# A change to a kernel

A Trainium2 kernel in raw Bass. Each change is traced through the code before it is run; then its result is given, and at the end why.

## The inputs

From the reference program:

~~~python
D_MODEL = 1024
BATCH = 1
SEQ = 512
DEPTH = 2
DEC_BATCH = 8
DEC_SEQ = 1
PAST_LEN = 1024
PAGE_SIZE = 128
N_MIXERS = 2
N_CONV_LAYERS = (DEPTH + 1) // 2
N_ATTN_LAYERS = DEPTH // 2
SC_WIDTH = 3
GROUPS = ((128, 1), (512, 4), (2048, 16))
N_GROUPS = len(GROUPS)
H_SLOT = 8
HEAD_DIM = 64
ATTN_WIDTH = H_SLOT * HEAD_DIM
QKV_WIDTH = N_GROUPS * 3 * ATTN_WIDTH
N_BUCKETS = 32
MAX_DISTANCE = 2048
QB = 128
D_FF = 2816
FFN_CONV_WIDTH = 3
EPS = 1e-6
SCALE = HEAD_DIM ** -0.5
NEG = -1e30
kernel_name = 'hybrid_shortconv_dilated_swa_convffn_step'
_drawn_inputs = setup_inputs
def setup_inputs(seed: int = 0) -> dict:
    key = jax.random.key(seed)
    ks = jax.random.split(key, 24)
    def nrm(k, shape, scale):
        return scale * jax.random.normal(k, shape, jnp.float32)
    buf = [min(win, PAST_LEN) for win, _ in GROUPS]
    return {
        'x_prompt': nrm(ks[0], (BATCH, SEQ, D_MODEL), 1.0),
        'x_sample': nrm(ks[1], (DEC_BATCH, DEC_SEQ, D_MODEL), 1.0),
        'state_sc_conv': nrm(ks[2], (N_CONV_LAYERS, DEC_BATCH, SC_WIDTH - 1, D_MODEL), 1.0),
        'cache_kv_d1': nrm(ks[3], (N_ATTN_LAYERS, DEC_BATCH, buf[0], 2, H_SLOT, HEAD_DIM), 1.0),
        'cache_kv_d4': nrm(ks[4], (N_ATTN_LAYERS, DEC_BATCH, buf[1], 2, H_SLOT, HEAD_DIM), 1.0),
        'cache_kv_d16': nrm(ks[5], (N_ATTN_LAYERS, DEC_BATCH, buf[2], 2, H_SLOT, HEAD_DIM), 1.0),
        'state_ffn_conv': nrm(ks[6], (DEPTH, DEC_BATCH, FFN_CONV_WIDTH - 1, D_FF), 1.0),
        'norm_mix': 1.0 + nrm(ks[7], (DEPTH, D_MODEL), 0.02),
        'norm_ffn': 1.0 + nrm(ks[8], (DEPTH, D_MODEL), 0.02),
        'sc_w_in': nrm(ks[9], (N_CONV_LAYERS, D_MODEL, 3 * D_MODEL), D_MODEL ** -0.5),
        'sc_conv_w': nrm(ks[10], (N_CONV_LAYERS, SC_WIDTH, D_MODEL), SC_WIDTH ** -0.5),
        'sc_w_out': nrm(ks[11], (N_CONV_LAYERS, D_MODEL, D_MODEL), D_MODEL ** -0.5),
        'attn_w_qkv': nrm(ks[12], (N_ATTN_LAYERS, D_MODEL, QKV_WIDTH), D_MODEL ** -0.5),
        'attn_q_norm': 1.0 + nrm(ks[13], (N_ATTN_LAYERS, HEAD_DIM), 0.02),
        'attn_k_norm': 1.0 + nrm(ks[14], (N_ATTN_LAYERS, HEAD_DIM), 0.02),
        'attn_w_out': nrm(ks[15], (N_ATTN_LAYERS, ATTN_WIDTH, D_MODEL), ATTN_WIDTH ** -0.5),
        'rel_bias': nrm(ks[16], (N_BUCKETS, N_GROUPS * H_SLOT), 0.5),
        'ffn_w_gate': nrm(ks[17], (DEPTH, D_MODEL, D_FF), D_MODEL ** -0.5),
        'ffn_w_up': nrm(ks[18], (DEPTH, D_MODEL, D_FF), D_MODEL ** -0.5),
        'ffn_conv_w': nrm(ks[19], (DEPTH, FFN_CONV_WIDTH, D_FF), FFN_CONV_WIDTH ** -0.5),
        'ffn_conv_b': nrm(ks[20], (DEPTH, D_FF), 0.02),
        'ffn_w_down': nrm(ks[21], (DEPTH, D_FF, D_MODEL), D_FF ** -0.5),
    }
def setup_inputs(seed=0):
    import zlib
    import numpy as np
    out = dict(_drawn_inputs(seed))
    spreads = {}
    factors = {'attn_q_norm': 8.0, 'attn_k_norm': 4.128, 'ffn_conv_b': 5.049}
    for name, (base, spread) in spreads.items():
        noise = np.random.default_rng([zlib.crc32(name.encode()), seed]).standard_normal(out[name].shape)
        drawn = base * np.exp(spread * noise) if base else spread * noise
        out[name] = __import__('jax').numpy.asarray(drawn.astype(out[name].dtype))
    for name, factor in factors.items():
        out[name] = (out[name] * factor).astype(out[name].dtype)
    return out
~~~

## The kernel

This version passes the check below. Parts that the changes do not touch are left out, as marked.

~~~python
import math
from contextlib import ExitStack
import numpy as np
import concourse.bass as bass
from concourse import mybir
F32 = mybir.dt.float32
F32R = mybir.dt.float32r
ALU = mybir.AluOpType
ACT = mybir.ActivationFunctionType
AX_X = mybir.AxisListType.X
P = 128
D = 1024
DK = D // P
SEQ = 512
NS = 8
HALF = 260
HP = SEQ // 2
# ... lines 18 to 35 left out
BIG = 3.0e38
EPS = 1e-6
SCALE = DH ** -0.5
NCLS = 4
CW = SEQ + 2 + 3 * NS
CO = CW - 2
# ... lines 42 to 45 left out
PC_MIX, PC_FFN, PC_SCW = 0, 2 * DK, 4 * DK
PC_L = (7 * DK, 7 * DK + 4 * FK)
NPC = 7 * DK + 8 * FK
# ... lines 49 to 54 left out
def bias_onehot():
    t = np.zeros((NB + 1, VW), np.float32)
    for g, off, n, top in ((0, 0, V0, SEQ - 1), (1, V0, 256, P - 1), (2, V0 + 256, 256, P - 1)):
        step = (1, 1, NCLS)[g]
# ... lines 59 to 91 left out
        self.eng, self.sem, self.base = eng, sem, 0
# ... lines 93 to 102 left out
def build(nc, x_prompt, x_sample, state_sc, cache1, cache4, cache16, state_ffn, norm_mix, norm_ffn, sc_w_in,
# ... lines 104 to 112 left out
    with ExitStack() as ctx:
        def sb(name, shape, dt=F32):
            return ctx.enter_context(nc.sbuf_tensor(name, shape, dt))
        def sem(name):
            return ctx.enter_context(nc.semaphore(name))
        x = sb("x", [P, DK, 2, HALF])
        with ExitStack() as same:
            hh = same.enter_context(nc.sbuf_tensor("hh", [P, DK, 2, HALF], F32R))
            hl = same.enter_context(nc.sbuf_tensor("hl", [P, DK, 2, HALF], F32R))
        held = sb("held", [P, 2 * DK * 2 * HALF])
        r = sb("r", [P, 2, HALF])
        ssq = sb("ssq", [P, 2, HALF])
        wraw = sb("wraw", [P, 4, DK, P])
        wh = [sb(f"wh{s}", [P, DK, P], F32R) for s in range(2)]
        wl = [sb(f"wl{s}", [P, DK, P], F32R) for s in range(2)]
        u = sb("u", [P, CW])
        cv = sb("cv", [P, CO])
        sv = sb("sv", [P, CO])
        sq = sv[:, 0:2 * HALF].rearrange("p (h n) -> p h n", h=2)
        y32 = sb("y32", [P, 2, HALF])
        t1 = sb("t1", [P, 2, HALF])
        params = sb("params", [P, NPC])
# ... lines 135 to 138 left out
        ident = sb("ident", [P, P])
# ... lines 140 to 143 left out
        ACTB = 2 * FK * 2 * HALF
        with ExitStack() as same:
            yh_r = same.enter_context(nc.sbuf_tensor("yh", [P, FK, 2, HALF], F32R))[:]
            yl_r = same.enter_context(nc.sbuf_tensor("yl", [P, FK, 2, HALF], F32R))[:]
# ... lines 148 to 150 left out
        pos = [NYT * 2 * HALF]
        def attn(cols):
            o = pos[0]
            if o < FK * 2 * HALF < o + cols:
                o = (FK + NYT) * 2 * HALF
# ... lines 156 to 158 left out
        TT = SEQ + NS
# ... lines 160 to 163 left out
        pt_g0 = [attn(SEQ) for _ in range(2)]
        pos[0] = (FK + NYT) * 2 * HALF
        kv_tok = attn(2 * NG * 4 * 2 * P).rearrange("p (u g t k d) -> p u g t k d", u=2, g=NG, t=4, k=2)
        tb = attn(2 * TBW).rearrange("p (j n) -> p j n", j=2)
        lg = [attn(6 * P) for _ in range(2)]
        pt_g12 = newh_tok[:]
        o32 = t1
        skv = sb("skv", [P, 3, NS, P])
        samp = sb("samp", [P, 3 * NG, NS])
        row_q = sb("row_q", [NG * NS, P])
        row_kv = sb("row_kv", [2 * NG * NS, P])
        rb = sb("rb", [NB + 1, NG * H])
        acc = ctx.enter_context(nc.psum_tensor("acc", [P, 2, 2, 512], F32))
        M = ctx.enter_context(nc.psum_tensor("M", [P, 2, 512], F32))
        N = ctx.enter_context(nc.psum_tensor("N", [P, 2, 512], F32))
        chunk_loaded = [sem(f"chunk_loaded{s}") for s in range(4)]
        hi_done = sem("hi_done")
        split_done = sem("split_done")
        chunk_used = sem("chunk_used")
        acc_free = sem("acc_free")
# ... lines 184 to 189 stand in the diff
        xs_arrived = sem("xs_arrived")
        gain_rows_in = sem("gain_rows_in")
        rows_in = sem("rows_in")
        gains_in = sem("gains_in")
        rb_in = sem("rb_in")
        pool_set = sem("pool_set")
        setup_t = sem("setup_t")
        params_ready = sem("params_ready")
        gain_ready = sem("gain_ready")
        xt_ready = sem("xt_ready")
        x_ready = sem("x_ready")
        h_ready = sem("h_ready")
        sq_ready = sem("sq_ready")
        hl_ready = sem("hl_ready")
        ssq_ready = sem("ssq_ready")
        ms_ready = sem("ms_ready")
# ... lines 206 to 278 left out
        S_IN, S_OUT, S_GU0, S_DN0, S_QKV, S_WO, S_GU1, S_DN1 = stages
# ... lines 280 to 286 left out
        SLOT = NS * P
        def free_slot(i):
            o = 6 * P + i * SLOT
            return held[:, o:o + SLOT].rearrange("p (b d) -> p b d", b=NS)
# ... lines 291 to 296 left out
        W = 2 * NS
        sl, lt = u[0:W, 2:2 + NSC], u[:, 2 + NSC:2 + NSC + NG * W].rearrange("p (g m) -> p g m", g=NG)
        se, pts = cv[0:W, 0:NSC], cv[:, NSC:NSC + NG * W].rearrange("p (g m) -> p g m", g=NG)
        hots = y32[0:NB].rearrange("p h n -> p (h n)")[:, 0:NSC + 2]
        rbs = newh[0:NB, 0:NG * NP_ * W].rearrange("p (g q b h) -> p g q b h", g=NG, q=NP_, b=NS)
        B0, B1 = acc[:, 1, 0], acc[:, 1, 1]
        OUT = slice(2 * P, 3 * P)
        wo_h = yh_r[:, NYT:NYT + 2].rearrange("p f h n -> p (f h n)")[:, 0:DK * P].rearrange("p (m n) -> p m n", m=DK)
        wo_l = yl_r[:, NYT:NYT + 2].rearrange("p f h n -> p (f h n)")[:, 0:DK * P].rearrange("p (m n) -> p m n", m=DK)
        o = (NYT + 2) * 2 * HALF
        wo_raw = big[:, o:o + DK * P].rearrange("p (m n) -> p m n", m=DK)
        xin = big[:, 0:4 * D].rearrange("p (t n) -> p t n", t=4)
        xs_in = big[0:NS, 4 * D:5 * D]
        mix_rows = big[0:2 * DK, 10 * D:10 * D + P]
        rows = big[:, 5 * D:5 * D + 10 * P].rearrange("p (t n) -> p t n", t=10)
        hotb = big[0:NB + 1, 5 * D + 10 * P:5 * D + 10 * P + VW]
        vec_sb_t = big[0:H, 8 * D:8 * D + VW]
        ytok = big[:, 0:4 * D].rearrange("p (s n) -> p s n", s=4)
        xs_c = big[:, 4 * D:4 * D + DK * NS].rearrange("p (k n) -> p k n", k=DK)
# ... lines 316 to 321 stand in the diff
        @block.sync
        def _(sp):
            def load(st, it, c, w, k0, k1, col):
                g = st.chunk(it, c)
                sp.wait_ge(split_done, g + 1)
                sp.dma_start(wraw[:, c % 4, 0:k1 - k0, :], w[:, k0:k1, bass.ds(col, P)]) \
                    .then_inc(chunk_loaded[c % 4], 16)
            w = kmajor(sc_w_in[0])
            def load_in(it, c):
                load(S_IN, it, c, w, 0, DK, it * (4 * P) + (c % 3) * D + (c // 3) * P)
            x_tok = x_prompt[0].rearrange("(t p) n -> p t n", p=P)
            for i in range(4):
                s = slice(i * D // 4, (i + 1) * D // 4)
                sp.dma_start(xin[:, :, s], x_tok[:, :, s]).then_inc(x_in[i], 16)
                if i == 0:
# ... lines 337 to 460 left out
            for cc in range(9 * NP_):
# ... lines 462 to 471 left out
                if c == 8:
                    if p == 0:
                        sp.wait_ge(tab_out, 48)
                        sp.wait_ge(chunk_used, S_QKV.chunk0 + 1)
# ... lines 476 to 486 left out
            sp.wait_ge(chunk_used, S_QKV.chunk0 + 9 * NP_)
# ... lines 488 to 516 left out
        def _(pool):
            pool.memset(ident[:], 0.0).then_inc(pool_set, 1)
            pool.memset(rms_ones[:], 1.0 / D).then_inc(pool_set, 1)
            pool.memset(head_ones[:], 0.0).then_inc(pool_set, 1)
            pool.wait_ge(pool_set, 3)
            pool.affine_select(out=ident[:], in_=ident[:], compare_op=ALU.not_equal, fill=1.0, base=0,
                               pattern=[[-1, P]], channel_multiplier=1).then_inc(pool_set, 1)
            for i in range(2):
                pool.wait_ge(pool_set, 4 + i)
                s = slice(i * DH, i * DH + DH)
                pool.memset(head_ones[s, s], 1.0 / DH).then_inc(pool_set, 1)
# ... lines 528 to 531 left out
            with pool.Fori(0, NS) as b:
                n = 0
                for g, rows, pieces, desc in plan:
                    for i in range(pieces):
                        pool.wait_ge(chunk_used, b * 24 + (8 + 5 * n))
# ... lines 537 to 542 left out
            pool.wait_ge(copied, 16 * NS * 5)
# ... lines 544 to 552 left out
        def prompt(a):
            return a[:, :, 0:HP]
        def sample(a):
            return a[:, :, HP:HALF]
# ... lines 557 to 569 left out
        def _(act):
            ch = Chain(act, act_chain)
            act.dma_start(mix_rows, norm_mix.rearrange("l (k p) -> (l k) p", p=P)).then_inc(mix_rows_in, 16)
# ... lines 573 to 577 left out
            def split_hi(st, it, c):
                k = split_tiles(st, it, c)
                act.wait_ge(chunk_loaded[c % 4], st.loads(it, c))
                nc.scalar.activation(wh[c % 2][:, 0:k], wraw[:, c % 4, 0:k], ACT.Copy).then_inc(hi_done, 1)
            def step(st, it, c, last=False):
                g = st.chunk(it, c)
                act.wait_ge(chunk_used, g + 1)
                if last and c >= st.per_body - 2:
                    return
                for di, cc in ahead(st, c):
                    split_hi(st, it + di, cc)
            def gained(norm, m, n):
                act.wait_ge(x_ready, n + 1)
                c = GAIN[norm]
                if norm != 3:
                    act.wait_ge(ssq_ready, n + 1)
                nc.scalar.activation(hh[:, bass.ds(m, 1)], x[:, bass.ds(m, 1)], ACT.Copy,
                                     scale=params[:, bass.ds(m + c, 1)]).then_inc(h_ready, 1)
                if norm == 3:
                    act.wait_ge(ssq_ready, n + 1)
                nc.scalar.activation(sq, x[:, bass.ds(m, 1)].rearrange("p o h n -> p (o h) n"),
                                     ACT.Square).then_inc(sq_ready, 1)
            def rms(norm):
                act.wait_ge(ms_ready, 2 * norm + 2)
                ch.after(nc.scalar.activation(r[:], r[:], ACT.Ln))
                nc.scalar.activation(r[:], r[:], ACT.Exp, scale=-0.5).then_inc(r_ready, 1)
            def conv_act(v, f, hist, keep, nk, wcol, bcol):
                act.wait_ge(conv_done, v + 1)
                act.wait_ge(rows_kept, v + 1)
                ch.after(nc.scalar.activation(u_rows[:, :, 0:2],
                                              hist[:, :, bass.ds(f, 1)].rearrange("p (b w) o -> p b (w o)", w=2),
                                              ACT.Copy))
                act.wait_ge(u_ready, v + 1)
                if bcol is None:
                    nc.scalar.activation(cv[:], u[:, 0:CO], ACT.Copy,
                                         scale=params[:, bass.ds(f + wcol, 1)]).then_inc(c0_ready, 1)
                else:
                    nc.scalar.activation(cv[:], u[:, 0:CO], ACT.Identity, bias=params[:, bass.ds(f + bcol, 1)],
                                         scale=params[:, bass.ds(f + wcol, 1)]).then_inc(c0_ready, 1)
                k = newh[:, 0:18 * nk].rearrange("p (x f) -> p x f", f=nk)[:, :, bass.ds(f, 1)]
                nc.scalar.activation(k[:, 0:16].rearrange("p (b w) o -> p b (w o)", w=2), u_rows[:, :, 1:3], ACT.Copy)
                nc.scalar.activation(k[:, 16:18].rearrange("p w o -> p (w o)"), u[:, SEQ:SEQ + 2],
                                     ACT.Copy).then_inc(rows_kept, 1)
            def y_hi(n, slot):
                act.wait_ge(y_ready, n + 1)
                nc.scalar.activation(yh_r[:, bass.ds(slot, 1)].rearrange("p o h n -> p (o h) n"), y32[:],
# ... lines 624 to 644 stand in the diff
                for c in range(3):
                    if v or c:
                        step(S_IN, it, 3 * j + c)
                if v == 0:
                    act.wait_ge(params_ready, 2)
                conv_act(v, v, hist_sc, newh, DK, PC_SCW, None)
                y_hi(v, v)
            ch.end()
            def ffn(layer, gu, dn, norm, v0, y0, x0, next_norm):
                nc.scalar.preload_act_table(ACT.Silu)
                pc = PC_L[layer]
                def gates(it, opened):
                    ch.begin(it, 2)
                    for i in range(2):
                        f = it * 2 + i
                        if i or not opened:
                            step(gu, it, 2 * i)
                        conv_act(f + v0, f, hist_ffn[:, layer], newh, FK, pc, pc + 3 * FK)
                        act.wait_ge(conv_done, f + (v0 + 2))
                        nc.scalar.activation(sv[:], cv[:], ACT.Silu).then_inc(silu_ready, 1)
                        step(gu, it, 2 * i + 1)
# ... lines 666 to 672 left out
                def down(it, last):
                    for c in range(12):
                        step(dn, it, c, last)
# ... lines 676 to 702 left out
            for c in range(8):
                it = c // 4
                step(S_OUT, it, c % 4)
# ... lines 706 to 722 left out
            def scale_unit(n):
                act.wait_ge(inv_sum, n + 1)
                nc.scalar.activation(lg[1], lg[1], ACT.Copy, scale=small[:, 11:12]).then_inc(p_ready1, 1)
            def pt_copies(n, bank):
                act.wait_ge(pt_ready, 2 * n + 1)
                nc.scalar.activation(pt_g0[0], bank[:, 0, :], ACT.Copy).then_inc(pt_kept, 1)
                act.wait_ge(pt_ready, 2 * n + 2)
                nc.scalar.activation(pt_g12, B1, ACT.Copy).then_inc(pt_kept, 1)
                nc.scalar.activation(pt_g0[1], bank[:, 1, :], ACT.Copy).then_inc(pt_kept, 1)
            def head_rms(q):
# ... lines 733 to 736 left out
                nc.scalar.activation(inv, inv, ACT.Exp, scale=-0.5).then_inc(inv_ready, 1)
            def squares(q):
                act.wait_ge(qk_ready, q + 1)
                nc.scalar.activation(sq, qk_t[:, q % 2, :].rearrange("p (h n) -> p h n", h=2),
                                     ACT.Square).then_inc(qsq_ready, 1)
            def keep_kv(p, g):
# ... lines 743 to 745 left out
                nc.scalar.activation(kv_tok[:, p % 2, g].rearrange("p t k d -> p k t d"),
                                     N[:].rearrange("p k (t d) -> p k t d", t=4), ACT.Copy).then_inc(kv_kept, 1)
            def keep_queries(ps, bank):
# ... lines 749 to 751 left out
                nc.scalar.activation(row_q[:], bank[0:NG * NS, 0:P], ACT.Copy).then_inc(rowq_kept, 1)
            def pair_y(pair):
                act.wait_ge(o_kept, pair * NCLS + NCLS)
                dst = yh_r[:, pair, :, 0:HP]
                nc.scalar.activation(dst, o32[:].rearrange("p h n -> p (h n)")[:, 0:SEQ]
                                     .rearrange("p (h n) -> p h n", h=2), ACT.Copy).then_inc(yh_ready, 1)
# ... lines 758 to 802 left out
            for j in range(NCLS):
# ... lines 804 to 811 left out
                if j == 2:
                    act.wait_ge(wo3_in, 16)
                    nc.scalar.activation(wo_h, wo_raw, ACT.Copy).then_inc(wo3_hi, 1)
            pair_y(p)
            sample_y(p, M[:, 1])
# ... lines 817 to 819 left out
            step(S_GU1, 0, 0)
# ... lines 821 to 824 left out
            for i in (0, 1, 3, 5, None, 7):
                if i is None:
                    act.wait_ge(fin_ts, 1)
                    nc.scalar.activation(ys_tok[:, 0:D // 2], M[0:NS, 0, :], ACT.Copy).then_inc(fin_act, 1)
                else:
                    t, h2 = i % 4, i // 4
                    act.wait_ge(fin_t, i + 1)
                    nc.scalar.activation(ytok[:, t, h2 * D // 2:(h2 + 1) * D // 2], piece_bank(i),
                                         ACT.Copy).then_inc(fin_act, 1)
        @block.vector
        def _(dve):
            V = nc.vector
            ch = Chain(dve, dve_chain)
            def split_lo(st, it, c):
                dve.wait_ge(hi_done, st.chunk(it, c) + 1)
                k = split_tiles(st, it, c)
                V.tensor_tensor(wl[c % 2][:, 0:k], wraw[:, c % 4, 0:k], wh[c % 2][:, 0:k].bitcast(F32),
                                ALU.subtract).then_inc(split_done, 1)
            def splits(st, it, c, last=False):
                if last and c >= st.per_body - 2:
                    return
                for di, cc in ahead(st, c):
                    split_lo(st, it + di, cc)
            def gained(norm, m, n, last=False):
                hm = hh[:, bass.ds(m, 1)].rearrange("p o h n -> p (o h) n").bitcast(F32)
                xm = x[:, bass.ds(m, 1)].rearrange("p o h n -> p (o h) n")
                dve.wait_ge(h_ready, n + 1)
                V.scalar_tensor_tensor(out=hl[:, bass.ds(m, 1)].rearrange("p o h n -> p (o h) n"), in0=xm,
                                       scalar=params[:, bass.ds(m + GAIN[norm], 1)], in1=hm,
                                       op0=ALU.mult, op1=ALU.subtract).then_inc(hl_ready, 1)
                dve.wait_ge(sq_ready, n + 1)
                dve.wait_ge(ssq_ready, n + 1)
                V.tensor_tensor(ssq[:], ssq[:], sq, ALU.add).then_inc(ssq_ready, 1)
            def rms(norm):
                dve.wait_ge(ms_ready, 2 * norm + 1)
                V.tensor_scalar(r[:], N[:, :, 0:HALF], EPS, None, ALU.add).then_inc(ms_ready, 1)
                if norm == 3:
                    splits(S_GU1, 0, 0)
                ch.after(V.memset(ssq[:], 0.0))
                dve.wait_ge(r_ready, norm + 1)
            def residual(st, it, c, par, m, n):
                xm = x[:, bass.ds(m, 1)].rearrange("p o h n -> p (o h) n")
                dve.wait_ge(chunk_used, st.chunk(it, c) + 1)
                V.tensor_tensor(xm, acc[:, par, :, 0:HALF], xm, ALU.add).then_inc(x_ready, 1)
                dve.wait_ge(x_ready, n + 1)
                dve.sem_inc(acc_free, 1)
            def taps(v, f, w1, w2):
                dve.wait_ge(c0_ready, v + 1)
                ch.after(V.scalar_tensor_tensor(out=cv[:], in0=u[:, 1:1 + CO], scalar=params[:, bass.ds(f + w1, 1)],
                                                in1=cv[:], op0=ALU.mult, op1=ALU.add))
                V.scalar_tensor_tensor(out=cv[:], in0=u[:, 2:2 + CO], scalar=params[:, bass.ds(f + w2, 1)],
                                       in1=cv[:], op0=ALU.mult, op1=ALU.add).then_inc(conv_done, 1)
            def y_lo(n, slot):
                dve.wait_ge(yh_ready, n + 1)
                V.tensor_tensor(yl_r[:, bass.ds(slot, 1)].rearrange("p o h n -> p (o h) n"), y32[:],
                                yh[:, bass.ds(slot, 1)].rearrange("p o h n -> p (o h) n"),
                                ALU.subtract).then_inc(yl_ready, 1)
                dve.wait_ge(yl_ready, n + 1)
            V.memset(small[:, 0:1], 0.0).then_inc(split_done, 4)
            V.memset(small[:, 7:8], EPS).then_inc(conv_done, 1)
            V.memset(u[:, 0:2], 0.0).then_inc(rows_kept, 1)
            V.memset(rb[NB:NB + 1, :], 1.0).then_inc(gain_ready, 1)
            V.memset(ssq[:], 0.0).then_inc(ssq_ready, 1)
# ... lines 888 to 919 stand in the diff
                it, j = v // 4, v % 4
                for c, dst in enumerate((bb[:], cc_[:], xx)):
                    k = 3 * j + c
                    dve.wait_ge(chunk_used, S_IN.chunk(it, k) + 1)
                    src = M if v == 0 and c == 2 else acc[:, k % 2]
                    V.tensor_tensor(dst, src[:, :, 0:HALF], r[:], ALU.mult).then_inc(acc_free, 1)
# ... lines 926 to 932 stand in the diff
                        V.tensor_copy(hist_ffn[:, 0].rearrange("p x f -> p (x f)"), N[:, 1, 0:16 * FK]) \
                            .then_inc(params_ready, 1)
                dve.wait_ge(acc_free, S_IN.tile(it, 3 * j + 2) + 3)
                dve.wait_ge(rows_kept, v + 1)
                V.tensor_tensor(u_prompt, prompt(cc_), prompt(xx), ALU.mult)
                V.tensor_tensor(u_new, sample(cc_), sample(xx), ALU.mult).then_inc(u_ready, 1)
                dve.wait_ge(u_ready, v + 1)
                taps(v, v, PC_SCW + DK, PC_SCW + 2 * DK)
                dve.wait_ge(conv_done, v + 2)
                ch.after(V.tensor_tensor(prompt(y32), prompt(bb), conv_prompt(cv), ALU.mult))
                ch.after(V.tensor_tensor(sample(y32), sample(bb), conv_rows(cv), ALU.mult))
# ... lines 944 to 950 stand in the diff
            dve.wait_ge(gains_in, 64)
            V.tensor_scalar(gq[:, 0:1], gq[:, 0:1], SCALE, None, ALU.mult).then_inc(gain_ready, 1)
            def rows_flush(n):
                dve.wait_ge(rows_t, n + 1)
                if n == 0:
                    V.tensor_copy(newh_tok[:, 0:P], N[:, 1, 0:P])
                    V.tensor_copy(newh_tok[0:16, P:2 * P], N[0:16, 1, P:2 * P]).then_inc(rows_tok, 1)
                else:
                    dve.wait_ge(out_done, 16 * (2 if n == 1 else 7 + 2 * NG))
                    nt = 18 * FK // 4
                    V.tensor_copy(newh_tok[0:nt, :], N[0:nt, 1, :]).then_inc(rows_tok, 1)
            for m in range(DK):
                it, c = m // 4, m % 4
                residual(S_OUT, it, c, c % 2, m, m + DK)
                splits(S_OUT, it, c)
                gained(1, m, m + DK)
                if m == 1:
                    rows_flush(0)
                    dve.wait_ge(vec_mm, 1)
                    V.tensor_copy(vec_sb_t[:, 0:1024], M[0:H].rearrange("p h n -> p (h n)"))
                    V.tensor_copy(vec_sb_t[:, 1024:1536], N[0:H, 0, :]).then_inc(vec_sb, 1)
# ... lines 972 to 974 left out
            def ffn(layer, gu, dn, v0, x0, next_norm, rows_n):
                pc = PC_L[layer]
                def gates(it, opened):
                    ch.begin(it, 6)
                    for i in range(2):
                        f = it * 2 + i
                        dve.wait_ge(chunk_used, gu.chunk(it, 2 * i) + 1)
                        dve.wait_ge(rows_kept, f + (v0 + 1))
                        V.tensor_tensor(u_prompt, acc[:, 0, :, 0:HP], prompt(r), ALU.mult)
                        V.tensor_tensor(u_new, acc[:, 0, :, HP:HALF], sample(r), ALU.mult).then_inc(u_ready, 1)
                        dve.wait_ge(u_ready, f + (v0 + 1))
                        dve.sem_inc(acc_free, 1)
                        if i or not opened:
                            splits(gu, it, 2 * i)
                        taps(f + v0, f, pc + FK, pc + 2 * FK)
                        dve.wait_ge(silu_ready, f + (layer * FK + 1))
                        V.tensor_tensor(prompt(t1), conv_prompt(sv), prompt(r), ALU.mult)
                        ch.after(V.tensor_tensor(sample(t1), conv_rows(sv), sample(r), ALU.mult))
                        dve.wait_ge(chunk_used, gu.chunk(it, 2 * i + 1) + 1)
                        ch.after(V.tensor_tensor(y32[:], acc[:, 1, :, 0:HALF], t1[:], ALU.mult))
                        dve.sem_inc(acc_free, 1)
                        dve.sem_inc(y_ready, 1)
                        splits(gu, it, 2 * i + 1)
# ... lines 998 to 1004 left out
                def down(it, last):
                    for c in range(12):
                        if c % 3 < 2:
                            dve.wait_ge(chunk_used, dn.chunk(it, c) + 1)
                            splits(dn, it, c, last)
                        else:
                            m = it * 4 + c // 3
                            residual(dn, it, c, (c // 3) % 2, m, m + x0)
                            splits(dn, it, c, last)
# ... lines 1014 to 1029 left out
            def unit_max(n, h2):
# ... lines 1031 to 1033 left out
                ch.after(V.tensor_tensor_reduce(out=lg[h2][:, 0:SEQ], in0=M[:, h2, :], in1=tb[:, h2, b0:b0 + SEQ],
                                                scale=-1.0, scalar=BIG, op0=ALU.add, op1=ALU.min,
# ... lines 1036 to 1040 left out
            def unit_scale(n):
                dve.wait_ge(e_ready, 2 * n + 1)
                ch.after(V.reciprocal(small[:, 3:4], small[:, 2:3]))
                V.tensor_scalar(lg[0], lg[0], small[:, 3:4], None, ALU.mult).then_inc(p_ready0, 1)
# ... lines 1045 to 1049 left out
            def tile_out(cc):
                p, c = divmod(cc, 9)
                g = c // 3
                dve.wait_ge(chunk_used, S_QKV.chunk(0, cc) + 1)
# ... lines 1054 to 1079 left out
            def normalise(p, i):
# ... lines 1081 to 1093 left out
                V.scalar_tensor_tensor(out=new_row(p, isk, g), in0=qk_t[:, q % 2, SEQ:TT], scalar=gq[:, isk:isk + 1],
                                       in1=iv[:, SEQ:TT], op0=ALU.mult, op1=ALU.mult).then_inc(norm_ready, 1)
            def keep_rows(ps):
# ... lines 1097 to 1099 left out
                V.tensor_copy(row_kv[:], B0[0:2 * NG * NS, OUT]).then_inc(row_kept, 1)
            def pair_y(pair):
                dve.wait_ge(yh_ready, pair + (DK + FK + 1))
                V.tensor_tensor(yl_r[:, pair, :, 0:HP], o32[:].rearrange("p h n -> p (h n)")[:, 0:SEQ]
                                .rearrange("p (h n) -> p h n", h=2), yh[:, pair, :, 0:HP],
                                ALU.subtract).then_inc(yl_ready, 1)
            def key_products(ps, g):
# ... lines 1107 to 1115 left out
                V.tensor_tensor(k, k, squery(ps, g)[0:SK[g]], ALU.mult).then_inc(samp_prod, 1)
            def key_sums(ps, g):
                dve.wait_ge(samp_prod, 3 * ps + g + 1)
                k = skey(ps, g)[0:SK[g]].rearrange("p b (h d) -> p (b h) d", h=2)
                V.tensor_reduce(out=lt[0:SK[g], g, :], in_=k, axis=AX_X, op=ALU.add).then_inc(samp_lt, 1)
# ... lines 1121 to 1124 left out
            def sample_norm(ps):
                dve.wait_ge(samp_e, ps + 1)
                ch.after(V.reciprocal(small[0:W, 5:6], small[0:W, 5:6]))
                V.tensor_scalar(se, se, small[0:W, 5:6], None, ALU.mult).then_inc(samp_p, 1)
# ... lines 1129 to 1133 left out
            def sample_y(ps, bank):
                dve.wait_ge(ys_hi, ps + 1)
                for h2 in range(2):
                    s = slice(h2 * DH, h2 * DH + DH)
                    last = V.tensor_tensor(yl_r[s, ps, :, HP:HALF],
# ... lines 1139 to 1187 left out
            def part_residual(m):
                xm = x[:, m]
                dve.wait_ge(chunk_used, S_WO.chunk(0, m) + 1)
                V.tensor_tensor(xm, acc[:, 0, :, 0:HALF], xm, ALU.add).then_inc(acc_free, 1)
# ... lines 1192 to 1198 left out
            for j in range(NCLS):
# ... lines 1200 to 1207 left out
                if j == 3:
# ... lines 1209 to 1211 left out
                    V.tensor_tensor(wo_l, wo_raw, wo_h.bitcast(F32), ALU.subtract).then_inc(wo3_lo, 1)
                if j:
                    unit_o(n - 1, N[:, 1])
                splits(S_WO, 0, 2 * j)
# ... lines 1216 to 1218 left out
                if j == 3:
                    sample_pts(p, M[:, 0])
                splits(S_WO, 0, 2 * j + 1)
# ... lines 1222 to 1224 left out
            unit_o(n0 + 3, N[:, 1])
            pair_y(p)
            sample_y(p, M[:, 1])
            def last_residual(m):
# ... lines 1229 to 1231 left out
                V.tensor_tensor(x[:, m], (M, N)[m % 2][:, :, 0:HALF], x[:, m], ALU.add).then_inc(x_ready, 1)
# ... lines 1233 to 1241 left out
            for j in range(2):
                last = V.tensor_copy(xs_c[:, :, j * HS:(j + 1) * HS], x[:, :, j, HP:HALF])
            last.then_inc(fin_xs, 1)
            for i in (2, 4, None, 6):
                if i is None:
                    dve.wait_ge(fin_ts, 1)
                    V.tensor_copy(ys_tok[:, D // 2:D], M[0:NS, 1, :]).then_inc(fin_dve, 1)
# ... lines 1249 to 1253 left out
        def _(pe):
            T = nc.tensor
            def transpose(out, in_):
                k = in_.shape[0]
                return T.transpose(out, in_, ident[0:k, 0:k])
            def products(st, it, c, par, nk, xh, xl, k0, first, last, inserts=None, free_d=2):
                g = st.chunk(it, c)
                pe.wait_ge(split_done, g + 5)
                for k in range(nk):
                    if inserts and k in inserts:
                        inserts[k]()
                    for n, (w, a) in enumerate(((wh, xh), (wh, xl), (wl, xh))):
                        for h2 in range(2):
                            ins = T.matmul(acc[:, par, h2, 0:HALF], w[c % 2][:, k, :], a[:, k0 + k, h2, :],
                                           start=(first and k == 0 and n == 0),
                                           stop=(last and k == nk - 1 and n == 2))
                ins.then_inc(chunk_used, 1)
            def free_acc(st, it, t, d=2):
                pe.wait_ge(acc_free, st.tile(it, t) + (3 - d))
            def mean_square(norm):
                pe.wait_ge(ssq_ready, (norm + 1) * DK + 1)
                for h2 in range(2):
                    ins = T.matmul(N[:, h2, 0:HALF], rms_ones[:], ssq[:, h2, :], start=True, stop=True)
                ins.then_inc(ms_ready, 1)
            def first_chunk(norm):
                def at(k):
                    pe.wait_ge(hl_ready, norm * DK + k + 1)
                    if k == DK - 1:
                        mean_square(norm)
                return {k: (lambda k=k: at(k)) for k in range(DK)}
            def k_step(dst, c, k, xh, xl, first, last):
                for n, (w, a) in enumerate(((wh, xh), (wh, xl), (wl, xh))):
                    for h2 in range(2):
# ... lines 1287 to 1332 stand in the diff
                    transpose(N[:, 0, 8 * FK + P:8 * FK + P + 5 * DK], rows[0:5 * DK, 0, :])
                    for i in range(2):
                        transpose(N[:, 0, i * 4 * FK:(i + 1) * 4 * FK], rows[0:4 * FK, 1 + i, :])
                    transpose(N[:, 0, 8 * FK:8 * FK + P], rows[:, 3, :])
                    for j in range(3):
                        n = min(P, 16 * FK - j * P)
                        ins = transpose(N[:, 1, j * P:j * P + n], rows[0:n, 4 + j, :])
                    ins.then_inc(setup_t, 1)
                ins = k_step(M, 0, k, hh, hl, k == 0, k == DK - 1)
            ins.then_inc(chunk_used, 1)
            def state_rows():
                pe.wait_ge(params_ready, 2)
                for j in range(3):
                    n = min(P, 16 * FK - j * P)
                    ins = transpose(N[:, 1, j * P:j * P + n], rows[0:n, 7 + j, :])
                ins.then_inc(setup_t, 1)
            for c in range(3, 12):
                free_acc(S_IN, 0, c)
                products(S_IN, 0, c, c % 2, DK, hh, hl, 0, True, True, {4: state_rows} if c == 3 else None)
            for c in range(12):
                free_acc(S_IN, 1, c)
                products(S_IN, 1, c, c % 2, DK, hh, hl, 0, True, True)
            pe.wait_ge(yl_ready, DK - 1)
            for c in range(2):
                free_acc(S_OUT, 0, c)
                pe.wait_ge(split_done, S_OUT.chunk(0, c) + 5)
                for k in range(DK - 1):
                    k_step(acc[:, c], c, k, yh_r, yl_r, k == 0, False)
            pe.wait_ge(yl_ready, DK)
            for c in range(2):
                k_step(acc[:, c], c, DK - 1, yh_r, yl_r, False, True).then_inc(chunk_used, 1)
            pe.wait_ge(rows_kept, DK + 1)
            pe.wait_ge(params_ready, 3)
            transpose(N[:, 1, 0:P], newh[:, 0:P])
            transpose(N[0:16, 1, P:2 * P], newh[:, P:P + 16]).then_inc(rows_t, 1)
            pe.wait_ge(rb_in, 32)
            pe.wait_ge(gain_ready, 1)
            for g, lo, out in ((0, 0, M[0:H, 0, :]), (0, 512, M[0:H, 1, :]),
                               (1, V0, N[0:H, 0, 0:256]), (2, V0 + 256, N[0:H, 0, 256:512])):
                w = out.shape[-1]
                ins = T.matmul(out, rb[:, g * H:(g + 1) * H], hotb[:, lo:lo + w], start=True, stop=True)
# ... lines 1374 to 1382 left out
            def ffn(layer, gu, dn, y0, norm):
                for c in range(4) if norm is not None else (2, 3):
                    free_acc(gu, 0, c)
                    products(gu, 0, c, c % 2, DK, hh, hl, 0, True, True, first_chunk(norm) if c == 0 else None)
                with pe.Fori(1, FK // 2) as it:
                    for c in range(4):
                        free_acc(gu, it, c)
                        products(gu, it, c, c % 2, DK, hh, hl, 0, True, True)
                pe.wait_ge(rows_kept, DK + (layer + 1) * FK + 1)
                nt = 18 * FK // 4
                for j in range(4):
                    ins = transpose(N[0:nt, 1, j * P:(j + 1) * P], newh[:, j * nt:(j + 1) * nt])
# ... lines 1395 to 1475 left out
            def query_row_transpose(ps):
                pe.wait_ge(norm_ready, 6 * ps + 5)
                transpose(M[0:NG * NS, 0, 0:P], samp[:, 0:NG].rearrange("p t b -> p (t b)")).then_inc(rowq_t, 1)
            def row_transpose(ps):
                transpose(B0[0:2 * NG * NS, OUT], samp[:, NG:3 * NG].rearrange("p t b -> p (t b)")).then_inc(row_t, 1)
# ... lines 1481 to 1595 left out
            pe.wait_ge(split_done, S_GU1.chunk(0, 0) + 5)
            for m in range(DK):
# ... lines 1598 to 1604 left out
                if m >= 2:
                    pe.wait_ge(hl_ready, m + (3 * DK - 1))
                    k_step(acc[:, 0], 0, m - 2, hh, hl, m == 2, False)
                if m == 5:
                    free_acc(S_GU1, 0, 1)
                    pe.wait_ge(split_done, S_GU1.chunk(0, 1) + 5)
                if m >= 5:
                    k_step(acc[:, 1], 1, m - 5, hh, hl, m == 5, False)
            pe.wait_ge(hl_ready, 4 * DK - 1)
            k_step(acc[:, 0], 0, DK - 2, hh, hl, False, False)
            pe.wait_ge(hl_ready, 4 * DK)
            k_step(acc[:, 0], 0, DK - 1, hh, hl, False, True).then_inc(chunk_used, 1)
# ... lines 1617 to 1619 left out
            ins.then_inc(chunk_used, 1)
# ... lines 1621 to 1659 left out
~~~

## The check

Each version is built for the chip and then run in the instruction-level simulator with its race detector on. The run must end, and the outputs must be finite and agree with the reference within bounds. A version can fail by a data race, a semaphore race, a deadlock, NaN or inf, wrong values, a read of memory that it has not written, or a refusal by the build. The simulator fills memory that was never written with NaN and refuses most reads of bytes that still belong to an earlier tile. The race detector takes semaphore waits and drains, with what follows from them, as order. Queue order serves between TensorE's matmuls and transposes, except in the row-tile case below; on another engine it does not order a compute instruction's write after an earlier compute instruction's read, whatever the distance. It also counts as data races, when nothing orders them, two engines on one PSUM bank and 32-partition quadrant, reads included; two matmuls from different row tiles of one tiling mode into one bank and quadrant; and two Pool instructions in which different Q7 cores both read or both write the same 16 partitions, the cores being counted from each operand's start partition. A wait on an engine's compute instruction covers its earlier compute instructions. Most reads of SBUF or PSUM bytes last written under another tensor's name are refused, padding included.

## Change 1, to the kernel above

~~~diff
--- before.py
+++ after.py
@@ -184,6 +184,9 @@
         dve_chain = sem("dve_chain")
         act_chain = sem("act_chain")
         x_in = [sem(f"x_in{i}") for i in range(4)]
+        hi_first = sem("hi_first")
+        lo_first = sem("lo_first")
+        rows_split = sem("rows_split")
         x_even = sem("x_even")
         x_odd = sem("x_odd")
         mix_rows_in = sem("mix_rows_in")
@@ -316,6 +319,10 @@
         ys_tok = big[0:NS, 5 * D:6 * D]
         OUT_ALL = 16 * (2 + 2 * 5 + 2 * NG + 9)
         PIECE = ((0, 1), (0, 2), (1, 1), (0, 3), (1, 2), (0, 4), (1, 4), (0, 6))
+        def x_bank(m):
+            return (M[:, 0], M[:, 1], N[:, 0], N[:, 1])[m % 4].rearrange("p (h n) -> p h n", h=2)
+        def x_square(m):
+            return (t1[:], sq)[m % 2] if m else ssq[:]
         def piece_bank(i):
             return (M[:, 0], M[:, 1], N[:, 0], N[:, 1], acc[:, 0, 0], acc[:, 0, 1], acc[:, 1, 0], acc[:, 1, 1])[i]
         block = ctx.enter_context(nc.Block())
@@ -624,21 +631,39 @@
                                      ACT.Copy).then_inc(yh_ready, 1)
             nc.scalar.preload_act_table_set("natural_log_exp_and_others")
             act.wait_ge(params_ready, 1)
+            def x_high(m):
+                act.wait_ge(xt_ready, m + 1)
+                nc.scalar.activation(hh[:, m, :, 0:HP], x_bank(m), ACT.Copy,
+                                     scale=params[:, PC_MIX + m:PC_MIX + m + 1]).then_inc(h_ready, 1)
+            def x_copy(m):
+                act.wait_ge(hl_ready, m + 1)
+                nc.scalar.activation(x[:, m, :, 0:HP], x_bank(m), ACT.Copy).then_inc(x_odd, 1)
+            x_high(0)
+            act.wait_ge(chunk_loaded[0], 16)
+            nc.scalar.activation(wh[0][:, 0:DK // 2], wraw[:, 0, 0:DK // 2], ACT.Copy).then_inc(hi_first, 1)
+            x_high(1)
+            nc.scalar.activation(wh[0][:, DK // 2:DK], wraw[:, 0, DK // 2:DK], ACT.Copy).then_inc(hi_done, 1)
+            x_high(2)
+            x_copy(1)
+            x_high(3)
+            x_copy(3)
+            split_hi(S_IN, 0, 1)
+            x_high(4)
+            x_high(5)
+            x_copy(5)
+            x_high(6)
+            x_high(7)
+            x_copy(7)
             for m in range(DK):
+                if m >= 2:
+                    act.wait_ge(ssq_ready, m)
                 if m % 2:
-                    act.wait_ge(xt_ready, m + 1)
-                    nc.scalar.activation(x[:, m, :, 0:HP], M[:, 1, :].rearrange("p (h n) -> p h n", h=2),
-                                         ACT.Copy).then_inc(x_odd, 1)
                     act.wait_ge(x_odd, (m + 1) // 2)
                 else:
                     act.wait_ge(x_even, m // 2 + 1)
-                nc.scalar.activation(hh[:, m], x[:, m], ACT.Copy,
-                                     scale=params[:, PC_MIX + m:PC_MIX + m + 1]).then_inc(h_ready, 1)
-                if m < 2:
-                    split_hi(S_IN, 0, m)
-                act.wait_ge(ssq_ready, m + 1)
-                nc.scalar.activation(sq if m else ssq[:], x[:, m], ACT.Square).then_inc(sq_ready, 1)
-            step(S_IN, 0, 0)
+                nc.scalar.activation(x_square(m), x[:, m], ACT.Square).then_inc(sq_ready, 1)
+                if m == 4:
+                    step(S_IN, 0, 0)
             rms(0)
             for v in range(DK):
                 it, j = v // 4, v % 4
@@ -888,32 +913,59 @@
             V.memset(small[:, 6:7], 0.0).then_inc(acc_free, 2)
             dve.wait_ge(setup_t, 1)
             V.tensor_copy(params[:, 0:2 * DK], N[:, 1, 0:2 * DK]).then_inc(params_ready, 1)
+            dve.wait_ge(setup_t, 2)
             V.tensor_copy(x[:, :, :, HP:HALF],
-                          N[:, 1, 64:64 + DK * NS].rearrange("p (m h n) -> p m h n", m=DK, h=2))
+                          N[:, 1, 64:64 + DK * NS].rearrange("p (m h n) -> p m h n", m=DK, h=2)).then_inc(rows_split, 1)
+            dve.wait_ge(rows_split, 1)
+            dve.wait_ge(params_ready, 1)
+            gained_rows = cv[:, 0:DK * NS].rearrange("p (m h n) -> p m h n", m=DK, h=2)
+            V.tensor_tensor(gained_rows.rearrange("p m h n -> p m (h n)"),
+                            N[:, 1, 64:64 + DK * NS].rearrange("p (m n) -> p m n", m=DK),
+                            params[:, PC_MIX:PC_MIX + DK].rearrange("p (m o) -> p m o", o=1).to_broadcast([P, DK, NS]),
+                            ALU.mult).then_inc(rows_split, 1)
+            dve.wait_ge(rows_split, 2)
+            V.tensor_copy(hh[:, :, :, HP:HALF], gained_rows).then_inc(rows_split, 1)
+            dve.wait_ge(rows_split, 3)
+            V.tensor_tensor(hl[:, :, :, HP:HALF], gained_rows, hh[:, :, :, HP:HALF].bitcast(F32),
+                            ALU.subtract).then_inc(rows_split, 1)
+            def x_low(m):
+                dve.wait_ge(h_ready, m + 1)
+                V.scalar_tensor_tensor(out=hl[:, m, :, 0:HP], in0=x_bank(m),
+                                       scalar=params[:, PC_MIX + m:PC_MIX + m + 1],
+                                       in1=hh[:, m, :, 0:HP].bitcast(F32), op0=ALU.mult,
+                                       op1=ALU.subtract).then_inc(hl_ready, 1)
             def x_copy(m):
-                dve.wait_ge(xt_ready, m + 1)
-                V.tensor_copy(x[:, m, :, 0:HP], M[:, 0, :].rearrange("p (h n) -> p h n", h=2)).then_inc(x_even, 1)
+                V.tensor_copy(x[:, m, :, 0:HP], x_bank(m)).then_inc(x_even, 1)
+            x_low(0)
+            dve.wait_ge(hi_first, 1)
+            V.tensor_tensor(wl[0][:, 0:DK // 2], wraw[:, 0, 0:DK // 2], wh[0][:, 0:DK // 2].bitcast(F32),
+                            ALU.subtract).then_inc(lo_first, 1)
+            x_low(1)
             x_copy(0)
+            dve.wait_ge(hi_done, 1)
+            V.tensor_tensor(wl[0][:, DK // 2:DK], wraw[:, 0, DK // 2:DK], wh[0][:, DK // 2:DK].bitcast(F32),
+                            ALU.subtract).then_inc(split_done, 1)
+            x_low(2)
+            x_copy(2)
+            x_low(3)
+            split_lo(S_IN, 0, 1)
+            x_low(4)
+            x_low(5)
+            x_copy(4)
+            x_low(6)
+            x_low(7)
+            x_copy(6)
             for m in range(DK):
-                if m < 2:
-                    split_lo(S_IN, 0, m)
-                if m % 2 == 0 and m + 2 < DK:
-                    if m:
-                        x_copy(m + 2)
-                dve.wait_ge(h_ready, m + 1)
-                V.scalar_tensor_tensor(out=hl[:, m], in0=x[:, m], scalar=params[:, PC_MIX + m:PC_MIX + m + 1],
-                                       in1=hh[:, m].bitcast(F32), op0=ALU.mult, op1=ALU.subtract).then_inc(hl_ready, 1)
-                if m == 0:
-                    x_copy(2)
                 dve.wait_ge(sq_ready, m + 1)
                 dve.wait_ge(ssq_ready, m + 1)
                 if m:
-                    V.tensor_tensor(ssq[:], ssq[:], sq, ALU.add).then_inc(ssq_ready, 1)
+                    V.tensor_tensor(ssq[:], ssq[:], x_square(m), ALU.add).then_inc(ssq_ready, 1)
                 else:
                     dve.sem_inc(ssq_ready, 1)
+                if m == 4:
+                    splits(S_IN, 0, 0)
             dve.wait_ge(x_odd, DK // 2)
             dve.sem_inc(x_ready, DK)
-            splits(S_IN, 0, 0)
             rms(0)
             bb, cc_, xx = t1, y32, sv[:, 0:2 * HALF].rearrange("p (h n) -> p h n", h=2)
             for v in range(DK):
@@ -926,7 +978,7 @@
                     if v or c:
                         splits(S_IN, it, k)
                     if v == 0 and c == 1:
-                        dve.wait_ge(setup_t, 2)
+                        dve.wait_ge(setup_t, 3)
                         V.tensor_copy(params[:, 7 * DK:NPC], N[:, 0, 0:8 * FK])
                         V.tensor_copy(params[:, 2 * DK:7 * DK], N[:, 0, 8 * FK + P:8 * FK + P + 5 * DK])
                         V.tensor_copy(hist_sc[:].rearrange("p x f -> p (x f)"), N[:, 0, 8 * FK:8 * FK + P])
@@ -944,7 +996,7 @@
                 dve.sem_inc(y_ready, 1)
                 y_lo(v, v)
                 if v == 0:
-                    dve.wait_ge(setup_t, 3)
+                    dve.wait_ge(setup_t, 4)
                     V.tensor_copy(hist_ffn[:, 1].rearrange("p x f -> p (x f)"), N[:, 1, 0:16 * FK]) \
                         .then_inc(params_ready, 1)
             ch.end()
@@ -1287,46 +1339,68 @@
                         ins = T.matmul(dst[:, h2, 0:HALF], w[c % 2][:, k, :], a[:, k, h2, :],
                                        start=(first and n == 0), stop=(last and n == 2))
                 return ins
-            pe.wait_ge(pool_set, 6)
+            def warm(n):
+                for _ in range(n):
+                    T.matmul(acc[:, 1, 1, 0:P], ident[:], ident[:], start=True, stop=True)
+            def x_transpose(m):
+                if m % 2 == 0:
+                    pe.wait_ge(x_in[m // 2], 16)
+                if m == 3:
+                    pe.wait_ge(rows_split, 4)
+                if m >= 4:
+                    pe.wait_ge((x_even, x_odd)[m % 2], (m - 4) // 2 + 1)
+                for t in range(4):
+                    ins = transpose(x_bank(m).rearrange("p h n -> p (h n)")[:, t * P:(t + 1) * P],
+                                    xin[:, t, m * P:(m + 1) * P])
+                ins.then_inc(xt_ready, 1)
+            pe.wait_ge(pool_set, 4)
+            warm(4)
             pe.wait_ge(mix_rows_in, 16)
-            transpose(N[:, 1, 0:2 * DK], mix_rows)
+            transpose(N[:, 1, 0:2 * DK], mix_rows).then_inc(setup_t, 1)
+            warm(2)
             pe.wait_ge(xs_arrived, 16)
             for m in range(DK):
                 ins = transpose(N[:, 1, 64 + m * NS:64 + (m + 1) * NS], xs_in[:, m * P:(m + 1) * P])
             ins.then_inc(setup_t, 1)
-            def x_transpose(m):
-                if m % 2 == 0:
-                    pe.wait_ge(x_in[m // 2], 16)
-                if m >= 2:
-                    pe.wait_ge((x_even, x_odd)[m % 2], m // 2)
-                for t in range(4):
-                    ins = transpose(M[:, m % 2, t * P:(t + 1) * P], xin[:, t, m * P:(m + 1) * P])
-                ins.then_inc(xt_ready, 1)
-            for m in range(2):
-                x_transpose(m)
+            x_transpose(0)
+            x_transpose(1)
+            warm(4)
             free_acc(S_IN, 0, 0)
             free_acc(S_IN, 0, 1)
+            pe.wait_ge(rows_split, 4)
             for m in range(DK):
-                if m + 2 < DK:
-                    x_transpose(m + 2)
-                pe.wait_ge(hl_ready, m + 1)
-                if m == 0:
-                    pe.wait_ge(split_done, 5)
-                ins = k_step(acc[:, 0], 0, m, hh, hl, m == 0, m == DK - 1)
+                if m:
+                    if m + 2 < DK:
+                        x_transpose(m + 2)
+                    pe.wait_ge(hl_ready, m + 1)
+                    if m == DK // 2:
+                        pe.wait_ge(split_done, 5)
+                    ins = k_step(acc[:, 0], 0, m, hh, hl, False, m == DK - 1)
+                else:
+                    for n, (w, a) in enumerate(((wh, hh), (wh, hl), (wl, hh))):
+                        pe.wait_ge(*((hi_first, 1), (hl_ready, 1), (lo_first, 1))[n])
+                        if n == 0:
+                            pe.wait_ge(h_ready, 1)
+                        if n == 2:
+                            x_transpose(2)
+                        for h2 in range(2):
+                            T.matmul(acc[:, 0, h2, 0:HALF], w[0][:, 0, :], a[:, 0, h2, :], start=(n == 0), stop=False)
                 if m == DK - 1:
                     ins.then_inc(chunk_used, 1)
-                if m == 2:
+                if m == 4:
                     pe.wait_ge(split_done, 6)
-                if m >= 2:
-                    k_step(acc[:, 1], 1, m - 2, hh, hl, m == 2, False)
-            k_step(acc[:, 1], 1, DK - 2, hh, hl, False, False)
-            k_step(acc[:, 1], 1, DK - 1, hh, hl, False, True).then_inc(chunk_used, 1)
-            mean_square(0)
+                if m >= 4:
+                    k_step(acc[:, 1], 1, m - 4, hh, hl, m == 4, False)
+            for m in range(4, DK):
+                ins = k_step(acc[:, 1], 1, m, hh, hl, False, m == DK - 1)
+            ins.then_inc(chunk_used, 1)
             pe.wait_ge(split_done, 7)
             pe.wait_ge(x_even, DK // 2)
             pe.wait_ge(x_odd, DK // 2)
             for k in range(DK):
-                if k == 4:
+                if k == 2:
+                    mean_square(0)
+                if k == 6:
                     pe.wait_ge(ms_ready, 2)
                     pe.wait_ge(rows_in, 16 * 11)
                     pe.wait_ge(gain_rows_in, 16 * 2)
~~~

### Trace

**Step 1. Hunks in order.**
- Semaphores: adds `hi_first`, `lo_first`, `rows_split`.
- Helpers: `x_bank(m)` rotates over M0, M1, N0, N1. `x_square(m)` rotates over `t1` and `sq`, with `ssq` for m = 0.
- ACT: `x_high` writes `hh` prompt columns straight from PSUM, `x_copy` handles odd m, chunk 0's hi part is split in halves, and squares move to a later loop with `step(S_IN, 0, 0)` at m = 4.
- DVE: `setup_t` is now waited at 1 for `params` and at 2 for the sample rows. Sample columns of `hh`/`hl` go through `cv`. Adds `x_low`, even `x_copy`, and chunk 0's lo part in halves.
- DVE later: the `setup_t` waits 2 and 3 become 3 and 4.
- PE: `pool_set` wait 6 becomes 4, `warm` matmuls go into acc[:,1,1], the mix transpose gets its own `setup_t` increment, `x_transpose` uses four banks, the chunk 0 and 1 loops are rearranged, and `mean_square(0)` moves to k = 2.

**Step 2. Does the count of `setup_t` still agree?** Increments on PE: mix transpose gives 1, sample transposes 2, the parameter rows 3, `state_rows` 4. DVE waits 1, 2, 3, 4 in that order. The numbers agree.

**Step 3. Chunk 0 in halves.** ACT writes wh[0] k 0..3, `hi_first` 1, then k 4..7, `hi_done` 1. DVE writes wl[0] k 0..3 after `hi_first`, then k 4..7 after `hi_done` 1, taking `split_done` from 4 to 5. PE at m = 0 waits `hi_first`, `h_ready`, `hl_ready`, `lo_first`; at m = 4 it waits `split_done, 5`. Each k is covered. Chunk 1 raises `split_done` to 6, waited at `if m == 4`. Chunk 2 needs 7, from `splits(S_IN, 0, 0)` at DVE m = 4.

**Step 4. Can the m = 4 split lock up?** ACT's `step` needs `chunk_used` 1, hence `hl_ready` 8 and `split_done` 6. All x_high and x_low calls come before both loops. x_transpose(7) needs `x_odd` 2, which x_copy(3) gives, also before. DVE's split then needs `hi_done` 3, which ACT supplies after square 4; square 4 needs `ssq_ready` 4, reached by DVE's m = 2 add. No cycle.

**Step 5. Squares buffers.** `ssq_ready`: memset 1, m = 0 gives 2, the m = 1 add 3, and so on to 9. Square 3 overwrites `sq` after `ssq_ready` 3, so the add of m = 1 has finished reading. Square 4 overwrites `t1` after 4, the add of m = 2. Square 0 writes `ssq` without a direct wait on the memset, but `x_even` 1 comes from a later DVE compute instruction, and a wait on an engine's compute instruction covers its earlier compute instructions.

**Step 6. Reuse of the four x banks.** x_transpose(4) waits `x_even` 1: x_copy(0) follows x_low(0), which waited for ACT's x_high(0). x_transpose(5) waits `x_odd` 1: ACT's x_copy(1) waited `hl_ready` 2, so DVE's read is over. For 6 and 7 the waits are 2 and 2, naming x_copy(2) and x_copy(3). ACT and DVE never read one x bank unordered. x_transpose(3) overwrites N1 after `rows_split` 4, which follows the DVE reads of the sample rows.

**Step 7. Sample columns.** DVE writes `gained_rows`, `hh`, `hl` with `rows_split` waits between. PE waits `rows_split, 4` before chunk 0. The product takes one PSUM input and one SBUF input, legal on VectorE. ACT's whole-row square reads the sample part of x, ordered through `x_even`, or `hl_ready` for odd m.

**Step 8. Bank N1 during setup.** The mix result and the sample rows share N[:,1]: columns 0:16 and 64:128, over all 128 partitions. Formerly PE incremented `setup_t` only after both sets of transposes, so DVE read a bank PE had left. Now PE runs

`transpose(N[:, 1, 0:2 * DK], mix_rows).then_inc(setup_t, 1)`, `warm(2)`, `pe.wait_ge(xs_arrived, 16)`, then eight transposes into `N[:, 1, 64 + m * NS:...]`.

DVE, released by `setup_t` 1, runs `V.tensor_copy(params[:, 0:2 * DK], N[:, 1, 0:2 * DK]).then_inc(params_ready, 1)`.

Is that DVE read ordered before the sample transposes? PE's only wait between is `xs_arrived`, a load of `xs_in`; its issuing line is left out. No printed line makes that load depend on `params_ready`, and the load can already be complete when PE gets there. `warm(2)` occupies acc[:,1,1] for a time and orders nothing on DVE. PE's wait on `rows_split` comes only after these transposes.

So a PE write and a DVE read meet on one bank in all four quadrants with no semaphore. The disjoint columns do not help: the Trainium skill's PSUM page says a different address in the same bank and quadrant still collides, and that guarding goes by bank and quadrant. This stays open as a PSUM bank conflict.

**Step 9. The lowered `pool_set` wait.** Pool counts three memsets, then the `affine_select` (4), then two `head_ones` blocks (5 and 6). `ident` and `rms_ones` are complete at 4. The old wait of 6 also ordered `head_ones` before PE. The printed lines show no other wait on 5 or 6 by PE. The reads of `head_ones` are in left-out lines, so a second unordered pair is possible but rests on unseen code.

**Step 10. Tail.** `mean_square(0)` at k = 2 writes N after `x_even` 4 and `x_odd` 4, so all x reads of N are over. It needs `ssq_ready` 9, whose DVE chain does not depend on chunk 2's matmuls. At k = 6 `ms_ready` 2 protects N before the parameter transposes. These stand.

**Step 11. Weighing.** Counts and the new pipeline hold. The first fault met is at the start: the DVE copy of the mix gains from N1 is unordered with PE's sample-row transposes into N1, a bank conflict the race detector counts. The missing order for `head_ones` would come later and is less sure. The forecast is a data race; a pass would need `xs_arrived` to be tied to the gains by an unseen line.

Verdict before the run: it fails with a data race (chance of passing: 8 in 100).

### Result

The version failed with a data race.

~~~text
PsumBankConflict: PSUM bank conflict (core 0): PE WRITE(N) and the earlier DVE READ(N) both use PSUM bank 7, partitions 0-31, and nothing orders them: the earlier instruction is DVE instruction #7 and engine PE is only synchronized with DVE instructions through #0.
Prior Instruction I-2278 : DVE TensorCopy wait:S[setup_t]>=1 out=[dt.float32@params_set:[[232, 128], [1, 16]]] in=[dt.float32@N_set+512:[[1024, 128], [1, 16]]]  update:S[params_ready]++1
Current Instruction I-4254 :  PE Matmult wait:S[xs_arrived]>=16 out=[dt.float32@N_set+576:[[1024, 128], [1, 8]]] in=[dt.float32@ident_set:[[128, 8], [1, 8]], dt.float32@big_set+4096:[[22880, 8], [1, 128]]] start_tensor_calc=True stop_tensor_calc=True is_transpose=True tile_size=(32, 128) tile_position=(0, 0) 
~~~

## Trying a fix

Step 8 found this. DVE I-2278, the `params` copy released by `setup_t` 1, meets PE I-4254, the first sample transpose, in bank 7 (`N[:, 1]`). PE needs a wait on `params_ready` 1 first. Step 9's dropped `pool_set` 6 is restored later as well.

~~~diff
--- before.py
+++ after.py
@@ -1360,4 +1360,5 @@
             warm(2)
             pe.wait_ge(xs_arrived, 16)
+            pe.wait_ge(params_ready, 1)
             for m in range(DK):
                 ins = transpose(N[:, 1, 64 + m * NS:64 + (m + 1) * NS], xs_in[:, m * P:(m + 1) * P])
@@ -1403,4 +1404,5 @@
                 if k == 6:
                     pe.wait_ge(ms_ready, 2)
+                    pe.wait_ge(pool_set, 6)
                     pe.wait_ge(rows_in, 16 * 11)
                     pe.wait_ge(gain_rows_in, 16 * 2)
~~~

`params_ready` 1 is raised by the DVE copy itself, which needs only `setup_t` 1, so the new wait orders the bank and closes no cycle. The sample copy still follows at `setup_t` 2. Pool reaches 6 unaided, so that wait is safe too. No count changes. The remaining risk is a later fault hidden until now in the rearranged start or in left-out lines. Chance of passing: 84 in 100.

The patched version passed the check.

The run confirms that `pe.wait_ge(params_ready, 1)` cures the conflict; the patched version was not run on a chip. It gives up the overlap of the sample transposes with the `params` copy. Raising `setup_t` only after those transposes would also mend it, but would undo the early release. `pe.wait_ge(pool_set, 6)` was not tested alone, and its need rests on left-out readers of `head_ones`.

## Why change 1 failed

The rule that decides is in the check and the Trainium skill's PSUM page: order is by bank and quadrant, and disjoint columns still collide. In the kernel before the change, one `setup_t` increment came after both sets of transposes, so the DVE read started only when they were complete. By that page an overlap on a chip raises `PSUM_COLLISION` and can corrupt the read; whether timing makes them meet was not run.

The trace in hindsight. Step 8 decided it, and its point that `warm(2)` "orders nothing on DVE" holds. It left the issue of the `xs_arrived` load open because that line is left out; the message closes this, since PE was synchronized with DVE only through #0 despite that wait.

Step 9's count holds: three memsets, then `affine_select` at 4, then 5 and 6. Its possible second fault, `head_ones`, rests on left-out readers, and the failing run did not report it.

To carry over. When one semaphore increment after several PSUM writes is split so that a reader starts earlier, check whether the remaining writes go to the same bank and quadrants, and whether any wait orders them after that reader. A wait on a DMA load does not do so unless the load itself depends on the reader.
